# A change to a kernel

A Trainium2 kernel in Tile. Each change is traced through the code before it is run; then its result is given, and at the end why.

## The inputs

From the reference program:

~~~python
D_MODEL = 1024
BATCH = 1
SEQ = 512
DEPTH = 1
GRID_W = 64
CTX_LEN = 256
HEAD_DIM = 64
A_HEADS = 4
A_KV_HEADS = 2
A_WIDTH = A_HEADS * HEAD_DIM
A_KV_WIDTH = A_KV_HEADS * HEAD_DIM
HY_WIDTH = 256
HY_ORDER = 2
HY_IN = (HY_ORDER + 1) * HY_WIDTH
HY_BANDS = 16
HY_EMB_DIM = 1 + 2 * HY_BANDS
HY_HIDDEN = 64
HY_FILTER_CH = 2 * HY_ORDER * HY_WIDTH
HY_FAST_DECAY = 0.3
HY_SLOW_DECAY = 1.5
HY_TARGET = 1e-2
D_HEADS = 4
D_VALUE_DIM = 2 * HEAD_DIM
D_WIDTH = D_HEADS * D_VALUE_DIM
D_QK_WIDTH = D_HEADS * 2 * HEAD_DIM
MIX_WIDTH = A_WIDTH + HY_WIDTH + D_WIDTH
IN_SPLITS = (A_WIDTH, A_WIDTH + A_KV_WIDTH, A_WIDTH + 2 * A_KV_WIDTH, A_WIDTH + 2 * A_KV_WIDTH + HY_IN, A_WIDTH + 2 * A_KV_WIDTH + HY_IN + D_QK_WIDTH, A_WIDTH + 2 * A_KV_WIDTH + HY_IN + 2 * D_QK_WIDTH)
IN_WIDTH = A_WIDTH + 2 * A_KV_WIDTH + HY_IN + 2 * D_QK_WIDTH + D_WIDTH
D_FF = 2816
ROPE_THETA = 10000.0
Q_BLOCK = 128
EPS = 1e-6
kernel_name = 'hybrid_parallel_heads_flow_block'
~~~

The reference program's inputs, by name, type and shape:

~~~text
x: float32 [1, 512, 1024]
c: float32 [1, 1024]
ctx: float32 [1, 256, 1024]
c_ctx: float32 [1024]
norm1_g: float32 [1, 1024]
norm2_g: float32 [1, 1024]
w_mod: float32 [1, 1024, 6144]
b_mod: float32 [1, 6144]
w_in: float32 [1, 1024, 2816]
qn_a: float32 [1, 64]
kn_a: float32 [1, 64]
qn_d: float32 [1, 64]
kn_d: float32 [1, 64]
lam_q1: float32 [1, 64]
lam_k1: float32 [1, 64]
lam_q2: float32 [1, 64]
lam_k2: float32 [1, 64]
hy_conv_w: float32 [1, 3, 768]
hy_conv_b: float32 [1, 768]
hy_fw1: float32 [1, 33, 64]
hy_fb1: float32 [1, 64]
hy_fw2: float32 [1, 64, 64]
hy_fb2: float32 [1, 64]
hy_fw3: float32 [1, 64, 1024]
hy_fb3: float32 [1, 1024]
hy_freq: float32 [1, 64]
hy_bias: float32 [1, 2, 256]
g_out: float32 [1, 1024]
w_out: float32 [1, 1024, 1024]
w_up: float32 [1, 1024, 5632]
ffn_conv_w: float32 [1, 3, 2816]
ffn_conv_b: float32 [1, 2816]
w_down: float32 [1, 2816, 1024]
~~~

## The kernel

This version passes the check below. Parts that the changes do not touch are left out, as marked.

~~~python
import math
import numpy as np
import concourse.bass as bass
import concourse.tile as tile
from concourse import mybir
F32 = mybir.dt.float32
F32R = mybir.dt.float32r
AF = mybir.ActivationFunctionType
ALU = mybir.AluOpType
AX = mybir.AxisListType
PSUM = bass.MemoryType.PSUM
NOSYNC = mybir.DependencyInfo(mybir.DependencyClass.NoSync, mybir.DependencyReason.DATA)
P = 128
POOL_COMBINE = lambda tt: True
WO_LO = "ppppvvvv"
D_C, D_T, D_V = 1, 3, 5
LATE = 16
WO_AT = (24, 26, 28)
TAIL = (2, 0, 0, 0, 0, 0, 7, 0, 0, 2)
EVAC_A = lambda c, hh: True
D = 1024
T = 512
TC = 256
NK = D // P
FF = 2816
NFF = FF // P
EPS = 1e-6
LAM_INIT = 0.8 - 0.6 * math.exp(-0.3 * 0)
QK_SCALE = 64 ** -0.5
C_C, C_CC, C_N1, C_N2, C_HW, C_HB, C_GO, C_BM, C_FB1, C_FB2, C_FREQ, C_LAM, C_BS, NCOL = (
    0, 8, 16, 24, 32, 50, 56, 64, 96, 97, 98, 99, 103, 119)
def block_kernel(tc, x, ctxt, small, ffs, wmod1, wmod2, whyd, wqkvd, woutd, wupd, wdownd,
                 fw1d, fw2d, fw3d, hbiasd, gains, identd, zTd, decayd, dftd, coefd, roped, out, dbg=None):
    nc = tc.nc
    V, S, G, T_ = nc.vector, nc.scalar, nc.gpsimd, nc.tensor
    dma = nc.sync.dma_start
    def pool(name, bufs=1, side="left", space=None):
        kw = dict(name=name, bufs=bufs, reuse_waits="tile")
        if space is not None:
            kw["space"] = space
        else:
            kw["side"] = side
        cm = tc.tile_pool(**kw)
        p = cm.__enter__()
        p_close[id(p)] = cm
        return p
    p_close = {}
    def close(p):
        p_close.pop(id(p)).__exit__(None, None, None)
    def f(ap):
        return ap.bitcast(F32)
    def hi_of(dst, src, eng):
        if eng == "a":
            return S.copy(dst, src)
        elif eng == "v":
            V.tensor_copy(dst, src)
        else:
            G.tensor_scalar(dst, src, 1.0, 0.0, ALU.mult, ALU.add)
    def lo_of(dst, src, hi, eng):
        e = V if eng == "v" else G
        return e.tensor_tensor(dst, src, f(hi), ALU.subtract)
    def mm3(o, ah, al, bh, bl, start, stop):
        i0 = T_.matmul(o, ah, bh, start=start, stop=False)
        T_.matmul(o, ah, bl, start=False, stop=False)
        return i0, T_.matmul(o, al, bh, start=False, stop=stop)
    class Bank:
        def __init__(self, tile_):
            self.t, self.last = tile_, None
        def mm3(self, o, ah, al, bh, bl, stop):
            i0, i1 = mm3(o, ah, al, bh, bl, self.last is None, stop)
            if self.last is not None:
                tc.add_manual_dep(i0.ins, self.last.ins.name, NOSYNC, reason="order in the bank")
            self.last = i1
    cst = pool("cst")
    wp = pool("wp")
# ... lines 76 to 80 left out
    def pa(name):
        return psB.tile([P, 512], F32, tag="a", bufs=3, name=name)
    def pt(name):
        return psB.tile([P, 512], F32, tag="t", bufs=3, name=name)
    def pp(name):
        return psB.tile([P, 512], F32, tag="p", bufs=2, name=name)
    def big(name, shape=(P, 1024)):
        t = tmp.tile([P, 1024], F32, tag="b", bufs=4, name=name)
        return t
    class Stream:
        def __init__(self, pl, units, heng, leng, rb=3, hb=2, tag="w", rpl=None):
            self.pl, self.units, self.heng, self.leng = pl, units, heng, leng
            self.rb, self.hb, self.tag = rb, hb, tag
            self.rpl, self.rtag = (rpl, "wr") if rpl is not None else (pl, tag + "r")
            self.raw, self.split = {}, {}
        def load(self, i):
            if i < len(self.units) and i not in self.raw:
                r = self.rpl.tile([P, 1024], F32, tag=self.rtag, bufs=self.rb, name=f"{self.tag}r{i}")
                dma(r, self.units[i])
                self.raw[i] = r
        def prep(self, i):
            if i < len(self.units) and i not in self.split:
                self.load(i)
                r = self.raw[i]
                h = self.pl.tile([P, 1024], F32R, tag=self.tag + "h", bufs=self.hb, name=f"{self.tag}h{i}")
                l = self.pl.tile([P, 1024], F32R, tag=self.tag + "l", bufs=self.hb, name=f"{self.tag}l{i}")
                hi_of(h, r, self.heng(i))
                lo_of(l, r, h, self.leng(i))
                self.split[i] = (h, l)
        def get(self, i, ahead=None):
            a = self.hb if ahead is None else ahead
            for j in range(i, i + a):
                self.prep(j)
            for j in range(i + a, i + a + self.rb - 1):
                self.load(j)
            return self.split[i]
    fil = pool("fil", side="right")
    fil1 = pool("fil1", side="right")
    smA = fil1.tile([NCOL, P], F32, name="smA")
    dma(smA, small)
    ident = cst.tile([P, P], F32, name="ident")
    dma(ident, identd)
    zT = fil1.tile([33, T], F32, name="zT")
    dma(zT, zTd)
    fw1 = fil1.tile([33, 64], F32, name="fw1")
    dma(fw1, fw1d)
    rowt = [fil.tile([2, 512], F32, tag="rows", bufs=1, name=f"rows{n}") for n in range(3)]
    mraw = {}
    def mod1_load(*units):
        for i in units:
            mraw[i] = raw1.tile([P, 1024], F32, tag="r", bufs=7, name=f"mraw{i}")
            ins = dma(mraw[i], wmod1[i])
        return ins
    def mod1_spare(i, pl, nm, shape):
        r = pl.tile(shape, F32, tag=nm, bufs=1, name=f"mraw{i}")
        r2 = r.rearrange("p a c -> p (a c)")
        for j in range(r2.shape[1] // 1024):
            mraw[i + j] = r2[:, j * 1024:(j + 1) * 1024]
            dma(mraw[i + j], wmod1[i + j])
    mod1_load(4)
    fw2 = fil1.tile([P, 64], F32, name="fw2")
# ... lines 142 to 144 left out
    fw3 = fil1.tile([65, 1024], F32, name="fw3")
    dma(fw3, fw3d)
    mod1_load(6)
    decay = fil1.tile([P, 4, 256], F32, name="decay")
    dma(decay, decayd.rearrange("(a p) c -> p a c", p=P))
    hbias = fil.tile([1, 512], F32, name="hbias")
# ... lines 151 to 153 left out
    ones = cst.tile([P, P], F32, name="ones")
    V.memset(ones, 1.0)
    epsc = cst.tile([P, 1], F32, name="epsc")
    V.memset(epsc, EPS)
    mhalf = cst.tile([P, 64], F32, name="mhalf")
    V.memset(mhalf, -0.5)
    def rstd_of(o, ss, n, k):
        G.tensor_scalar(o, ss, 1.0 / n, EPS, ALU.mult, ALU.add)
        G.tensor_tensor(o, o, mhalf[:, :k], ALU.pow)
    cols = cst.tile([P, NCOL], F32, name="cols")
    t0 = pt("smAT")
    T_.transpose(t0[:, :NCOL], smA, ident[:NCOL, :NCOL])
    V.tensor_copy(cols, t0[:, :NCOL])
    sv = cst.tile([P, 16], F32, name="sv")
    S.activation(sv, cols[:, C_C:C_C + 16], AF.Silu)
    scol = cst.tile([P, 8, 2], F32, name="scol")
    for v in range(2):
        V.tensor_copy(scol[:, :, v], sv[:, 8 * v:8 * v + 8])
    TWO_PI = 2.0 * math.pi
# ... lines 173 to 175 left out
    MAGIC = 1.5 * 2.0 ** 23
    PI_LO = 3.1415925
    def ftmp(name):
        return fil.tile([P, 512], F32, tag="tmp", bufs=9, name=name)
    def sin_layer(dst, ps, bcol, name):
        ar, kk = ftmp(name + "a")[:, :256], ftmp(name + "k")[:, :256]
        V.tensor_scalar(ar, ps, cols[:, bcol:bcol + 1], cols[:, C_FREQ:C_FREQ + 1], ALU.add, ALU.mult)
        V.tensor_scalar(kk, ar, 1.0 / TWO_PI, MAGIC, ALU.mult, ALU.add)
        V.tensor_scalar(kk, kk, -MAGIC, None, ALU.add)
        for cw in (CW1, CW2, CW3):
            V.scalar_tensor_tensor(ar, kk, -cw, ar, ALU.mult, ALU.add)
        ins = V.tensor_scalar(ar, ar, PI_LO, -PI_LO, ALU.min, ALU.max)
        for o, i in dst:
            S.activation(o, ar[i], AF.Sin)
        return ins
    mps = pp("modc")
    def mod1_columns(n):
        for i in range(4):
            c = 8 + 8 * n + 2 * i
            T_.matmul(mps[:, c:c + 2], rowt[n][:, i * P:(i + 1) * P], ident[0:2, 0:2], start=True, stop=True)
    def mod1_steps():
        for n in range(3):
            t0 = pt(f"mod{n}")
            for k in range(8):
                w = mraw[4 + 4 * n + k // 2]
                T_.matmul(t0[0:2], scol[:, k], w[:, (k % 2) * 512:(k % 2 + 1) * 512], start=k == 0, stop=k == 7)
                if k == 1 and n:
                    mod1_columns(n - 1)
                if k == 7:
                    S.copy(rowt[n], t0[0:2])
                yield
    macc = [raw1.tile([P, 512], F32, name=f"mac{v}") for v in range(2)]
    def shift_step(u):
        for k in (2 * u, 2 * u + 1):
            r = mraw[u][:, (k % 2) * 512:(k % 2 + 1) * 512]
            for v in range(2):
                w = sv[:, 8 * v + k:8 * v + k + 1]
                if k == 0:
                    V.tensor_scalar(macc[v], r, w, None, ALU.mult)
                else:
                    ins = V.scalar_tensor_tensor(macc[v], r, w, macc[v], ALU.mult, ALU.add)
        return ins
    def shift_sums():
        for i in range(4):
            for v in range(2):
                T_.matmul(mps[:, 2 * i + v:2 * i + v + 1], macc[v][:, i * P:(i + 1) * P], ones[:, 0:1],
                          start=True, stop=True)
    mod1_run = mod1_steps()
    def mod1(n):
        for _ in range(n):
            next(mod1_run, None)
    dft = {}
    names = ("ce", "se", "co", "so", "ceT", "seT")
    def load_dft(g):
        pl, tg, bf = (raw1, "r", 7) if g < 2 else (wp, "wr", 3)
        stage = pl.tile([P, 1024], F32, tag=tg, bufs=bf, name=f"dft_{g}")
        st = stage.rearrange("p (m a f) -> p m a f", m=2, a=2)
        dma(st, dftd[2 * g:2 * g + 2].rearrange("m (a p) f -> p m a f", p=P))
        h = dfp.tile([P, 2, 2, 256], F32R, name=f"dfh{g}")
        l = dfp.tile([P, 2, 2, 256], F32R, name=f"dfl{g}")
        hi_of(h, st, "a")
        lo_of(l, st, h, "p")
        for j in range(2):
            dft[names[2 * g + j]] = (h[:, j], l[:, j])
    ss = cst.tile([P, 6], F32, name="ss1")
    sx = cst.tile([P, 2, 6], F32, name="sx1")
    rs = cst.tile([P, 6], F32, name="rs1")
    xn = {}
    def normalise(a):
        xo = big(f"xo{a}")
        dma(xo, x[a * P:(a + 1) * P, :] if a < 4 else ctxt[(a - 4) * P:(a - 3) * P, :])
        for j in range(2):
            junk = ftmp(f"xs{a}{j}") if a < 4 else hm_of(f"xs{a}{j}")
            S.activation(junk, xo[:, j * 512:(j + 1) * 512], AF.Square, accum_out=sx[:, j, a:a + 1])
        G.tensor_tensor(ss[:, a:a + 1], sx[:, 0, a:a + 1], sx[:, 1, a:a + 1], ALU.add)
        rstd_of(rs[:, a:a + 1], ss[:, a:a + 1], D, 1)
        G.tensor_scalar(xo, xo, rs[:, a:a + 1], 0.0, ALU.mult, ALU.add)
        xn[a] = xo
    A14 = dfp.tile([P, 5, 512], F32, name="A14")
    A2 = dfp.tile([P, 4, 512], F32, name="A2")
    coef = dfp.tile([P, 4, 6], F32, name="coef")
    rn = dfp.tile([P, 512], F32, name="rn")
    last = [None] * 6
    fold = {"s": {}, "d": {}}
    def fold_of(kind, i):
        src = sd[:, :, "sd".index(kind)]
        for nm, op, e in (("p", ALU.add, V), ("m", ALU.subtract, G if i else V)):
            o = ftmp(f"fp{kind}{nm}{i}")
            e.tensor_tensor(o, src[:, i], src[:, i + 2], op)
            h = fop.tile([P, 512], F32R, tag=f"fh{nm}{i}", bufs=1, name=f"fh{kind}{nm}{i}")
            l = fop.tile([P, 512], F32R, tag=f"fl{nm}{i}", bufs=1, name=f"fl{kind}{nm}{i}")
            last[0] = hi_of(h, o, "a")
            last[1] = lo_of(l, o, h, "v" if kind == "s" or nm == "p" else "p")
            fold[kind][nm, i] = (h, l)
    def transform(o, mat, m, src, parts=(1, 0)):
        mh, ml = dft[mat]
        for i in parts:
            h, l = src(i)
            mm3(o, mh[:, i, m * P:(m + 1) * P], ml[:, i, m * P:(m + 1) * P], h, l, i == 1, i == 0)
    spec = {}
    def spectrum(kind, mt, parts=(1, 0)):
# ... lines 277 to 292 left out
    def transposed(grp, dh, dl, v, hm_tile):
        n = len(grp) * P
        for k in range(NK):
            t0 = pt(f"xT{v}{k}")
            for j, a in enumerate(grp):
                T_.transpose(t0[:, j * P:(j + 1) * P], xn[a][:, k * P:(k + 1) * P], ident)
            hm = hm_tile(f"hm{v}{k}")
            if k % 2:
                last[2] = V.tensor_scalar(hm[:, :n], t0[:, :n], gs1[:, v, k:k + 1], modc[:, k, v:v + 1], ALU.mult, ALU.add)
            else:
                S.activation(hm[:, :n], t0[:, :n], AF.Identity, scale=gs1[:, v, k:k + 1], bias=modc[:, k, v:v + 1])
            last[3] = hi_of(dh[:, k], hm[:, :n], "a")
            last[4 + k % 2] = lo_of(dl[:, k], hm[:, :n], dh[:, k], "p" if k % 2 else "v")
            yield
    order = tc.manual_schedule(engines={mybir.EngineType.PE})
    order.__enter__()
    lower, upper = slice(0, 64), slice(64, P)
    t0 = pa("f1")
    for h_, sl in ((0, lower), (1, upper)):
        T_.matmul(t0[sl, :256], fw1, zT[:, h_ * 256:(h_ + 1) * 256], start=True, stop=True)
    h1 = fil1.tile([P, 256], F32, name="h1")
    sin_layer([(h1, slice(0, P))], t0[:, :256], C_FB1, "s1")
    mod1(2)
    h2 = fil1.tile([65, T], F32, name="h2")
    V.memset(h2[64:65], 1.0)
    t0 = pa("f2")
    for sl in (lower, upper):
        T_.matmul(t0[sl, :256], fw2[sl], h1[sl], start=True, stop=True)
    ins = sin_layer([(h2[0:64, :256], lower), (h2[0:64, 256:], upper)], t0[:, :256], C_FB2, "s2")
    mod1(4)
# ... lines 323 to 330 left out
    sd = fil.tile([P, 4, 2, 512], F32, name="sd")
    hf0 = fil.tile([P, 512], F32, name="hf0")
    l1 = pp("l1")
    hsum = {}
    def filter_part(a):
        hf, habs = [], []
        for d in range(2):
            t0 = pa(f"f3_{a}{d}")
            T_.matmul(t0, h2[:, a * P:(a + 1) * P], fw3[:, d * 512:(d + 1) * 512], start=True, stop=True)
            hf.append(hf0 if a == 0 and d == 0 else ftmp(f"hf{a}{d}"))
            V.tensor_tensor(hf[d].rearrange("p (o c) -> p o c", o=2), t0.rearrange("p (o c) -> p o c", o=2),
                            decay[:, a:a + 1, :].broadcast_to([P, 2, 256]), ALU.mult)
# ... lines 343 to 349 left out
    def filter_norm(n):
        T_.matmul(l1, ones, hsum[aorder[n]], start=n == 0, stop=n == 3)
    for n, a in enumerate(aorder):
        filter_part(a)
        if n < 3:
# ... lines 355 to 371 left out
    nrm = fil.tile([P, 512], F32, name="nrm")
    S.activation(nrm, l1, AF.Identity, bias=epsc)
    with tc.issue_after(last[0].ins):
        for a in (0, 1):
            normalise(a)
        mod1_load(12, 13)
        for a in (2, 3):
            normalise(a)
    loaded = mod1_load(14, 15)
    spectrum("s", 0, (1,))
# ... lines 382 to 398 left out
    modc = cst.tile([P, 16, 2], F32, name="modc")
    mv = mps[:, :32].rearrange("p (i v) -> p i v", v=2)
    V.tensor_tensor(modc, mv, cols[:, C_BS:C_BS + 16].unsqueeze(2).broadcast_to([P, 16, 2]), ALU.add)
    gs1 = cst.tile([P, 2, 8], F32, name="gs1")
# ... lines 403 to 406 left out
    hTh = hTp.tile([P, NK, T], F32R, name="hTh")
    hTl = hTp.tile([P, NK, T], F32R, name="hTl")
    hm_of = lambda name: tmp.tile([P, 512], F32, tag="hm", bufs=2, name=name)
    tr = transposed((0, 1, 2, 3), hTh, hTl, 0, ftmp)
    for n in range(NK):
        next(tr)
        if n in (1, 3, 5):
            spectrum("d", (n + 1) // 2)
    order.__exit__(None, None, None)
    hT_end = last[3], last[5]
    with tc.issue_after(last[2].ins):
# ... lines 418 to 421 left out
    cTh = cTp.tile([P, NK, TC], F32R, name="cTh")
    cTl = cTp.tile([P, NK, TC], F32R, name="cTl")
    hyp = pool("hyp", side="right")
    yhn = qk.tile([P, 4, 256], F32, tag="yhn", bufs=1, name="yhn")
    pmh = hyp.tile([P, 4, 256], F32R, tag="pmh", bufs=1, name="pmh1")
    pml = hyp.tile([P, 4, 256], F32R, tag="pml", bufs=1, name="pml1")
    xg = [hyp.tile([P, 4, 256], F32, name=f"xg{i}") for i in range(2)]
# ... lines 429 to 431 left out
    for u in range(6):
        wh, wl = shy.get(u)
        if u == 2:
            load_dft(2)
        wh, wl = (w.rearrange("p (k c) -> p k c", k=NK) for w in (wh, wl))
        part, ct = u // 2, u % 2
        o = pa(f"hy{u}")
        for k in range(NK):
            mm3(o, wh[:, k], wl[:, k], hTh[:, k], hTl[:, k], k == 0, k == NK - 1)
        ut = hyp.tile([P, T], F32, tag="ut", bufs=2, name=f"ut{u}")
# ... lines 442 to 445 left out
        fo = hyp.tile([P, T], F32, tag="fo", bufs=1, name=f"ufo{u}")
# ... lines 447 to 453 left out
        t0 = pt(f"hyT{u}")
# ... lines 455 to 469 left out
    def conv(order, pmh, pml):
        oc = slice(order * 256, (order + 1) * 256)
        PM = {"P": Bank(pp(f"P{order}")), "M": Bank(pp(f"M{order}"))}
        for mt in range(4):
# ... lines 474 to 480 left out
            t1 = hyp.tile([P, 2, 256], F32, tag="t1", bufs=2, name=f"t1{order}{mt}")
            t2 = hyp.tile([P, 2, 256], F32, tag="t2", bufs=2, name=f"t2{order}{mt}")
# ... lines 483 to 486 left out
            yh_ = hyp.tile([P, 2, 256], F32R, tag="yh", bufs=2, name=f"yh{order}{mt}")
            yl_ = hyp.tile([P, 2, 256], F32R, tag="yl", bufs=2, name=f"yl{order}{mt}")
# ... lines 489 to 496 left out
        ms = hyp.tile([P, 512], F32, tag="t1", bufs=2, name=f"ms{order}")
# ... lines 498 to 500 left out
        for a, op, e in ((0, ALU.add, V), (2, ALU.subtract, G)):
            t = hyp.tile([P, 512], F32, tag="t2", bufs=2, name=f"pm{order}{a}")
            V.tensor_tensor(t, PM["P"].t, ms, op)
# ... lines 504 to 506 left out
    pmh2 = hyp.tile([P, 4, 256], F32R, tag="pmh", bufs=1, name="pmh2")
    pml2 = hyp.tile([P, 4, 256], F32R, tag="pml", bufs=1, name="pml2")
    fl = lambda t, a: t[:, a:a + 2].rearrange("p a c -> p (a c)")
    for a, op in ((0, ALU.add), (2, ALU.subtract)):
        t = hyp.tile([P, 512], F32, tag="t2", bufs=2, name=f"zf{a}")
# ... lines 512 to 515 left out
    ssh = cst.tile([P, 4], F32, name="ssh")
    for a in range(4):
        t = hyp.tile([P, 512], F32, tag="t1", bufs=2, name=f"yhsq{a}")
        S.activation(t[:, :256], yhn[:, a], AF.Square, accum_out=ssh[:, a:a + 1])
    rsh = cst.tile([P, 4], F32, name="rsh")
# ... lines 521 to 528 left out
    qd = qk.tile([P, 4, 512], F32, tag="qd", bufs=1, name="qd")
    qa = qk.tile([P, 4, 256], F32, tag="qa", bufs=1, name="qa")
    kd = [vy.tile([P, 6, 256], F32, tag=f"kd{i}", bufs=1, name=f"kd{i}") for i in range(2)]
    ka = vy.tile([P, 6, P], F32, name="ka")
    gbc = tmp.tile([P, 4, 64], F32, name="gbc")
    for i in range(4):
        dma(gbc[:, i, :], gains[i:i + 1, :].broadcast_to([P, 64]))
    rope = tmp.tile([P, 2, 4, 64], F32, name="rope")
    dma(rope, roped.rearrange("s (a p) d -> p s a d", p=P))
    def tables(i):
        a = tmp.tile([P, 4, 64], F32, tag="cg", bufs=2, name=f"cg{i}")
        b = tmp.tile([P, 4, 64], F32, tag="sg", bufs=2, name=f"sg{i}")
        gb = gbc[:, i:i + 1, :].broadcast_to([P, 4, 64])
        with tc.issue_after(hT_end[1].ins):
            G.tensor_tensor(a, rope[:, 0], gb, ALU.mult)
            G.tensor_tensor(b, rope[:, 1], gb, ALU.mult)
        return a, b
    QADD = G
    def y_tile(name):
        return yp.tile([P, 2, T], F32R, tag="y", bufs=8, name=name)
    def rows_of(t, n):
        return t.rearrange("p a c -> p (a c)")[:, :n]
    def stack_q(name, tiles, ps, early, res):
        t0 = ps("qT" + name)
        for tt in range(4):
            T_.transpose(t0[:, tt * P:(tt + 1) * P], tiles(tt), ident)
        if early:
            qhl, qs = y_tile("qhl" + name), y_tile("qs" + name)
        else:
            qhl = att.tile([P, 2, T], F32R, tag="qhl", bufs=1, name="qhl" + name)
            qs = att.tile([P, 2, T], F32R, tag="qs", bufs=2, name="qs" + name)
        qh, ql = qhl[:, 0], qhl[:, 1]
        hi_of(qh, t0, "a")
        yield
        lo_of(ql, t0, qh, "v")
        dma(f(qs[0:64, 0]), f(qh[0:64]))
        dma(f(qs[64:P, 0]), f(ql[0:64]))
# ... lines 566 to 569 left out
    def stack_k(name, tiles, ps, early, res):
        if early:
            kh, kl, *ks = (rows_of(y_tile(f"{n}{name}"), 768) for n in ("kh", "kl", "ks0", "ks1"))
        else:
            kh = att.tile([P, 768], F32R, tag="kh", bufs=1, name="kh" + name)
            kl = att.tile([P, 768], F32R, tag="kl", bufs=2, name="kl" + name)
            ks = att.tile([P, 2, 768], F32R, tag="ks", bufs=2, name="ks" + name)
            ks = [ks[:, 0], ks[:, 1]]
        for half in range(2):
            t0 = ps(f"kT{half}" + name)
            for i in range(3):
                T_.transpose(t0[:, i * P:(i + 1) * P], tiles(3 * half + i), ident)
            sl = slice(half * 384, half * 384 + 384)
            hi_of(kh[:, sl], t0[:, :384], "a")
            yield
            lo_of(kl[:, sl], t0[:, :384], kh[:, sl], "v")
            if half:
                for j in range(2):
                    for half in range(2):
                        dma(f(ks[j][64 * half:64 * half + 64]), f(kh[64 * j:64 * j + 64]))
                res["k"] = ks, kl
            yield
    jobs = [("d", h) for h in range(4)] + [("a", b) for b in range(2)]
    prepared = [{} for _ in jobs]
    def prepare(i, ps, early=False):
        kind, h = jobs[i]
        if kind == "d":
            yield from stack_q(f"d{h}", lambda tt: qd[:, tt, h * P:(h + 1) * P], ps, early, prepared[i])
            yield from stack_k(f"d{h}", lambda kt: kd[h // 2][:, kt, (h % 2) * P:(h % 2 + 1) * P], ps, early, prepared[i])
        else:
            yield from stack_q(f"a{h}", lambda tt: qa[:, tt, h * P:(h + 1) * P], ps, early, prepared[i])
            if h == 0:
                yield from stack_k("a", lambda kt: ka[:, kt], ps, early, prepared[i])
            else:
                prepared[i]["k"] = prepared[i - 1]["k"]
    nlam = cst.tile([P, 1], F32, name="nlam")
    lp = cst.tile([P, 4], F32, name="lp")
    V.tensor_tensor(lp[:, 0:1], cols[:, C_LAM:C_LAM + 1], cols[:, C_LAM + 1:C_LAM + 2], ALU.mult)
    V.tensor_tensor(lp[:, 1:2], cols[:, C_LAM + 2:C_LAM + 3], cols[:, C_LAM + 3:C_LAM + 4], ALU.mult)
    t0 = pt("lamps")
    T_.matmul(t0[:, :2], ones, lp[:, 0:2], start=True, stop=True)
    V.tensor_copy(lp[:, 0:2], t0[:, :2])
    V.memset(lp[:, 2:4], math.e)
# ... lines 613 to 617 left out
    mcol = cst.tile([P, 4, 8], F32, name="mcol")
    m2s = {"n": 0, "pl": m2, "end": 3 * NK}
    def mod2_step():
        if "due" in m2s:
# ... lines 622 to 625 left out
        m2s["n"] = n + 1
        g, k = n // NK, n % NK
        r = m2s["pl"].tile([P, D], F32, tag="mr", bufs=2, name=f"mraw{g}{k}")
        dma(r, wmod2[g, k])
        if k == 0:
            m2s["a"] = m2s["pl"].tile([P, D], F32, tag="ma", bufs=1, name=f"macc{g}")
            V.tensor_scalar(m2s["a"], r, sv[:, 0:1], None, ALU.mult)
        else:
            V.scalar_tensor_tensor(m2s["a"], r, sv[:, k:k + 1], m2s["a"], ALU.mult, ALU.add)
        if k == NK - 1:
            def due(a=m2s["a"]):
                t0 = m2s["ps"](f"mc{g}")
                for i in range(NK):
                    T_.matmul(t0[:, 2 * i:2 * i + 2], a[:, i * P:(i + 1) * P], ones[:, 0:2], start=True, stop=True)
                V.tensor_tensor(mcol[:, g], t0[:, 0:16:2], cols[:, C_BM + 8 * g:C_BM + 8 * g + 8], ALU.add)
            m2s["due"] = due
    m2s["ps"] = pt
# ... lines 643 to 647 left out
    for ci, ch in enumerate(corder):
# ... lines 649 to 654 left out
        for u in range(2):
            for _ in range(MOD2[ci]):
                mod2_step()
            wh, wl = squ.get(2 * ci + u)
            wh, wl = (w.rearrange("p (k c) -> p k c", k=4) for w in (wh, wl))
            for b, bank in enumerate(banks):
                th, tl = (hTh, hTl) if b < 2 else (cTh, cTl)
                for j in range(2):
                    tt = (2 * b + j) if b < 2 else j
                    sl = slice(tt * P, (tt + 1) * P)
                    for kk in range(4):
                        k = 4 * u + kk
                        bank.mm3(bank.t[:, j * 256:(j + 1) * 256], th[:, k, sl], tl[:, k, sl], wh[:, kk], wl[:, kk],
                                 j == 1 and k == NK - 1)
        for b, bank in enumerate(banks):
            bank = bank.t
# ... lines 671 to 674 left out
            if ch in (0, 1, 2, 3, 4, 5):
# ... lines 676 to 679 left out
                src = bv[:, :, :ngr, :]
                if ti not in tabs:
                    tabs[ti] = tables(ti)
                t512 = lambda nm: big(f"{nm}{ch}{b}")[:, :2 * ngr * 64].rearrange("p (j g d) -> p j g d", j=2, g=ngr)
                sq = t512("sq")
                S.activation(sq, src, AF.Square)
                s8 = tmp.tile([P, 2, ngr], F32, tag="s8", bufs=2, name=f"s8{ch}{b}")
                V.tensor_reduce(s8, sq, AX.X, ALU.add)
                r8 = tmp.tile([P, 2, ngr], F32, tag="r8", bufs=2, name=f"r8{ch}{b}")
# ... lines 689 to 713 left out
            if ch == 5:
                if b == 0:
                    for i in range(2):
                        t = vy.tile([P, 6, P], F32, name=f"va{i}")
                        G.memset(t, 0.0)
                        Vt.append(t)
                for i in range(2):
                    cs = slice(128 + 64 * i, 192 + 64 * i)
                    S.copy(Vt[i][:, kt0:kt0 + 2, 64 * i:64 * i + 64], b2[:, :, cs])
            if ch >= 6:
                if b == 0:
                    Vt += [vy.tile([P, 6, P], F32, tag=f"vd{ch}{i}", bufs=1, name=f"vd{ch}{i}") for i in range(2)]
                for i in range(2):
                    t = Vt[2 + 2 * (ch - 6) + i]
                    cs = slice(i * P, (i + 1) * P)
                    hi_of(t[:, kt0:kt0 + 2, :], b2[:, :, cs], "v" if i else "a")
    while m2s["n"] < m2s["end"] or "due" in m2s:
        mod2_step()
    close(m2)
# ... lines 733 to 736 left out
    psC = pool("psC", space=PSUM)
    att = pool("att")
    def ps_y(name):
        return psC.tile([P, 512], F32, tag="y", bufs=1, name=name)
    def ps_t(name):
        return psC.tile([P, 512], F32, tag="t", bufs=3, name=name)
    def ps_s(name):
        return psC.tile([P, 1024], F32, tag="s", bufs=2, name=name)
    def scores(name, qs, ks, kl, j, tt):
        s = ps_s("s" + name)
        ql = qs[:, j, tt * P:(tt + 1) * P]
        hr = slice(64 * j, 64 * j + 64)
        for c0, c1 in ((0, 512), (512, 768)):
            T_.matmul(s[:, c0:c1], ql, ks[j][:, c0:c1], start=True, stop=False)
            T_.matmul(s[:, c0:c1], qs[hr, j, tt * P:(tt + 1) * P], kl[hr, c0:c1], start=False, stop=True)
        return s
    def exp_of(name, s, stat):
        mx = att.tile([P, 1], F32, tag="mx", bufs=4, name="mx" + name)
        V.tensor_reduce(mx, s[:, :768], AX.X, ALU.max, negate=True)
        p_ = att.tile([P, 768], F32, tag="p", bufs=8, name="p" + name)
        S.activation(p_, s[:, :768], AF.Exp, bias=mx, scale=1.0, accum_out=stat)
        return p_
    va_split = []
    def split_va():
        for j in range(2):
            t = vy.tile([P, 2, 6, P], F32R, tag=f"kd{j}", bufs=1, name=f"vas{j}")
            hi_of(t[:, 0], Vt[j], "a")
            yield
            lo_of(t[:, 1], Vt[j], t[:, 0], "p")
            va_split.append(t)
            yield
    def at_tiles(m, kind, name):
        at = att.tile([P, 6, 256], F32R if kind == "a" else F32, tag="at", bufs=3, name="at" + name)
        if kind == "d":
            return at, None
        return at, [vy.tile([P, 3, 256], F32R, tag=f"vd{6 + m % 2}{i}", bufs=1, name=f"al{i}{name}") for i in range(2)]
    def natural(name, ysb):
        t0 = ps_t("yn" + name)
        for tt in range(4):
            T_.transpose(t0[:, tt * P:(tt + 1) * P], ysb[:, tt * P:(tt + 1) * P], ident)
        return t0
    def y3(name):
        return att.tile([P, 512], F32, tag="y3", bufs=3, name=name)
    Y = [None] * 8
    def y_out(slot, name, yn, rev=False):
        t0 = ps_t("yT" + name)
        for tt in range(4):
            T_.transpose(t0[:, tt * P:(tt + 1) * P], yn(tt), ident)
        yt = y_tile(f"Y{slot}")
        gc = cols[:, C_GO + slot:C_GO + slot + 1]
        parts = ((slice(0, 256), yt[:, 0, :256], yt[:, 1, :256]),
                 (slice(256, 512), yt[:, 0, 256:][:, ::-1], yt[:, 1, 256:][:, ::-1])) if rev else \
            ((slice(0, 512), yt[:, 0], yt[:, 1]),)
        for sl, h, l in parts:
            S.activation(h, t0[:, sl], AF.Copy, scale=gc)
        yield
        for sl, h, l in parts:
            V.scalar_tensor_tensor(l, t0[:, sl], gc, f(h), ALU.mult, ALU.subtract)
        Y[slot] = yt
        yield
    def finish_d(h, yps, rr):
# ... lines 798 to 806 left out
        s4 = att.tile([P, 3, 4], F32, tag="s4", bufs=2, name=f"s4d{h}")
# ... lines 808 to 817 left out
    sta = att.tile([P, 4, 4], F32, name="sta")
    rra = att.tile([P, 4, 4], F32, name="rra")
    sa = att.tile([P, 3, 4], F32, name="sa")
    yna = {}
    def finish_a(b, yps):
# ... lines 823 to 828 left out
        yn = att.tile([P, 4, 2, 64], F32, name=f"yna{b}")
# ... lines 830 to 847 left out
    steps = []
    for i, (kind, h) in enumerate(jobs):
        if kind == "d":
            steps += [(i, kind, h, tt, None) for tt in range(4)]
# ... lines 852 to 854 left out
    def front(n, jj):
        i, kind, h, tt, j = steps[n]
        qs, (ks, kl) = prepared[i]["q"], prepared[i]["k"]
        nm = f"{kind}{h}{tt}{j}{jj}"
        if kind == "a":
            if jj:
                return lambda: []
            s = scores(nm, qs, ks, kl, j, tt)
            return lambda: [exp_of(nm, s, sta[:, tt, 2 * h + j:2 * h + j + 1])]
        if tt == 0 and jj == 0:
            state["st", i] = att.tile([P, 4, 2], F32, tag="st", bufs=2, name=f"std{h}")
            state["rr", i] = att.tile([P, 4, 2], F32, tag="rr", bufs=3, name=f"rrd{h}")
        st = state["st", i]
        s = scores(nm, qs, ks, kl, jj, tt)
        return lambda: [exp_of(nm, s, st[:, tt, jj:jj + 1])]
    def combine(n, pj):
        i, kind, h, tt, j = steps[n]
# ... lines 872 to 876 left out
        ml = att.tile([P, 1], F32, tag="ml", bufs=4, name=f"ml{nm}")
# ... lines 878 to 883 left out
    def transposes(n, p_, hh):
        i, kind, h, tt, j = steps[n]
        nm = f"{kind}{h}{tt}{j}{hh}"
        if tt % 2 == 0 and hh == 0:
            state["at", n // 2] = at_tiles(n // 2, kind, nm)
        at, al = state["at", n // 2]
        sl = slice((tt % 2) * P, (tt % 2 + 1) * P)
        t0 = ps_t("T" + nm)
        for i in range(3):
            T_.transpose(t0[:, i * P:(i + 1) * P], p_[:, (3 * hh + i) * P:(3 * hh + i + 1) * P], ident)
        tv = t0[:, :384].rearrange("p (i q) -> p i q", i=3)
        hi = at[:, 3 * hh:3 * hh + 3, sl]
        hi_of(hi, tv, "a")
        if al:
            later.append(lambda: lo_of(al[hh][:, :, sl], tv, hi, "v"))
    def values(n):
        i, kind, h, tt, j = steps[n]
        hf_ = tt // 2
        at, al = state["at", n // 2]
        if ("y", i) not in state:
            state["y", i] = ps_y(f"y{kind}{h}")
        yps = state["y", i]
        o = yps[:, hf_ * 256:(hf_ + 1) * 256]
        for kt in range(3 * (tt % 2), 3 * (tt % 2) + 3):
            if kind == "d":
                T_.matmul(o, Vt[2 + h][:, kt], at[:, kt], start=kt == 0, stop=kt == 5)
            else:
                v = va_split[j]
                state["last"] = mm3(o, v[:, 0, kt], v[:, 1, kt], at[:, kt], al[kt // 3][:, kt % 3],
                                    j == 0 and kt == 0, j == 1 and kt == 5)[1]
        if tt % 2 and hf_ == 1 and j != 0:
            start(finish_d(h, yps, state["rr", i]) if kind == "d" else finish_a(h, yps))
    running = []
    later = []
    waiting = {}
    def start(g):
        running.append(g)
    def advance():
        for g in list(running):
            try:
                next(g)
            except StopIteration:
                running.remove(g)
    wo = {}
    po = {}
    korder = (4, 5, 6, 7, 2, 3, 0, 1)
    def wo_unit(n_):
        r = wp.tile([P, D], F32, tag="wr", bufs=3, name=f"or{n_}")
        dma(r, woutd[n_])
        if n_ in (2, 7):
            pl, tg, bf = wx, "x", 1
        elif n_ in (3, 4):
            pl, tg, bf = dp, "o", 2
        else:
            pl, tg, bf = wp, "w", 2
        h = pl.tile([P, D], F32R, tag=tg + "h", bufs=bf, name=f"oh{n_}")
        l = pl.tile([P, D], F32R, tag=tg + "l", bufs=bf, name=f"ol{n_}")
        hi_of(h, r, "a")
        lo_of(l, r, h, WO_LO[n_])
        wo[n_] = h.rearrange("p (k c) -> p k c", k=2), l.rearrange("p (k c) -> p k c", k=2)
    def po_of(tt, n):
        return po[tt // 2, n][:, (tt % 2) * 512:(tt % 2 + 1) * 512]
    def accumulate(tt, n, i0, i1):
        if (tt // 2, n) not in po:
            po[tt // 2, n] = ps_s(f"o{tt}{n}")
        sl = slice(tt * P, (tt + 1) * P)
        for i in range(i0, i1):
            wh, wl = wo[4 * n + i // 2]
            y = Y[korder[i]]
            mm3(po_of(tt, n), y[:, 0, sl], y[:, 1, sl], wh[:, i % 2], wl[:, i % 2], i == 0, i == 7)
    held = {}
    n = 0
    on = lambda d: 0 <= n - d < len(steps)
    E_ = mybir.EngineType
    order = tc.manual_schedule(engines={E_.PE, E_.DVE, E_.Activation})
    order.__enter__()
    while n < len(steps) + D_V:
        if n in WO_AT:
            wo_unit(WO_AT.index(n))
        if n in (0, 4, 8, 12, 18):
            start(prepare((0, 4, 8, 12, 18).index(n) + 1, ps_t))
        if n == 13:
            start(split_va())
        if n in (6, 7):
            b = n - 6
            start(y_out(2 + b, f"h{b}", lambda tt, b=b: yhn[:, tt, b * P:(b + 1) * P], rev=True))
        late = n >= LATE
        if late:
            if on(D_T):
                for hh in range(2):
                    transposes(n - D_T, held[n - D_T][0], hh)
                held.pop(n - D_T)
            if n - 1 in waiting:
                held[n - 1] = waiting.pop(n - 1)()
            if on(D_C):
                combine(n - D_C, held[n - D_C])
            while later:
                later.pop(0)()
            advance()
# ... lines 983 to 1001 left out
    for cnt in TAIL:
        for tt, i in fill[:cnt]:
            accumulate(tt, 0, i, i + 1)
        del fill[:cnt]
        advance()
    while running:
        advance()
    for tt, i in fill:
        accumulate(tt, 0, i, i + 1)
    order.__exit__(None, None, None)
    gs2 = cst.tile([P, 8], F32, name="gs2")
    V.scalar_tensor_tensor(gs2, mcol[:, 2], 1.0, cols[:, C_N2:C_N2 + 8], ALU.add, ALU.mult)
    close(att)
    close(vy)
    x1p = pool("x1p")
    h2p = pool("h2p")
    up_ = pool("up")
    dp = pool("dp")
    x1 = x1p.tile([P, 4, D], F32, name="x1")
    h2h = h2p.tile([P, NK, T], F32R, name="h2h")
    h2l = h2p.tile([P, NK, T], F32R, name="h2l")
    for n_ in range(3, 8):
        wo_unit(n_)
    for tt in range(4):
        dma(x1[:, tt], x[tt * P:(tt + 1) * P, :])
    mrow = x1p.tile([P, D], F32, name="mrow")
    def spread(i, pst):
        for n in range(2):
            t0 = pst(f"mr{i}{n}")
            for k in range(4):
                src = mcol[:, 3 * i, 4 * n + k:4 * n + k + 1].broadcast_to([P, P])
                T_.transpose(t0[:, k * P:(k + 1) * P], src, ident)
            S.copy(mrow[:, n * 512:(n + 1) * 512], t0)
    spread(0, ps_t)
    ss2 = cst.tile([P, 3, 4], F32, name="ss2")
    rs2 = cst.tile([P, 4], F32, name="rs2")
    xn2 = {}
    def project(tt, n, i0=0):
        accumulate(tt, n, i0, 8)
        o, ns = po_of(tt, n), slice(n * 512, (n + 1) * 512)
        t = dp.tile([P, 512], F32, tag="ot", bufs=2, name=f"ot{tt}{n}")
        V.tensor_tensor(t, o, mrow[:, ns], ALU.mult)
        V.tensor_tensor(x1[:, tt, ns], x1[:, tt, ns], t, ALU.add)
        S.activation(t, x1[:, tt, ns], AF.Square, accum_out=ss2[:, n, tt:tt + 1])
        if n:
            V.tensor_tensor(ss2[:, 2, tt:tt + 1], ss2[:, 0, tt:tt + 1], ss2[:, 1, tt:tt + 1], ALU.add)
            rstd_of(rs2[:, tt:tt + 1], ss2[:, 2, tt:tt + 1], D, 1)
            xo = dp.tile([P, D], F32, tag="xo2", bufs=2, name=f"xo2{tt}")
            S.activation(xo[:, :512], x1[:, tt, :512], AF.Copy, scale=rs2[:, tt:tt + 1])
            V.tensor_scalar(xo[:, 512:], x1[:, tt, 512:], rs2[:, tt:tt + 1], None, ALU.mult)
            xn2[tt] = xo
    def modulate2(pair):
        hs = slice(pair * 256, pair * 256 + 256)
        for k in range(NK):
            t0 = ps_t(f"xT2{pair}{k}")[:, :256]
            for j in range(2):
                T_.transpose(t0[:, j * P:(j + 1) * P], xn2[2 * pair + j][:, k * P:(k + 1) * P], ident)
            hm = dp.tile([P, 256], F32, tag="hm2", bufs=2, name=f"hm2{pair}{k}")
            V.tensor_scalar(hm, t0, gs2[:, k:k + 1], mcol[:, 1, k:k + 1], ALU.mult, ALU.add)
            hi_of(h2h[:, k, hs], hm, "a")
            lo_of(h2l[:, k, hs], hm, h2h[:, k, hs], "v")
    HB = 4
    su = Stream(up_, [wupd[i] for i in range(2 * NFF)], lambda i: "a", lambda i: "p" if i < 4 else "v", rb=3, hb=HB, tag="u", rpl=wp)
    def pair_of(i):
        if i % 2:
            return ps_t(f"ua{i}"), ps_t(f"uv{i}")
        t = ps_s(f"u{i}")
        return t[:, :512], t[:, 512:]
    def up(i, w_, o, sl):
        wh, wl = (w.rearrange("p (k c) -> p k c", k=NK) for w in su.get(2 * i + w_, 3))
        for k in range(NK):
            mm3(o[:, sl], wh[:, k], wl[:, k], h2h[:, k, sl], h2l[:, k, sl], k == 0, k == NK - 1)
    for tt in range(4):
        project(tt, 0, 6)
    project(0, 1)
    project(1, 1)
    modulate2(0)
    project(2, 1)
    project(3, 1)
    halves = {}
    for i in range(2):
        halves[i] = pair_of(i)
        for w_ in range(2):
            up(i, w_, halves[i][w_], slice(0, 256))
    modulate2(1)
    close(dp)
    close(wx)
    close(yp)
    close(qk)
    ep = pool("ep")
    smB = ep.tile([88, P], F32, name="smB")
    dma(smB, ffs)
    fcol = ep.tile([P, 88], F32, name="fcol")
    gT = ep.tile([P, NFF, T], F32, name="gT")
    t0 = ps_y("smBT")
    T_.transpose(t0[:, :88], smB, ident[:88, :88])
    V.tensor_copy(fcol, t0[:, :88])
    m2s["pl"], m2s["ps"], m2s["end"] = ep, ps_y, 4 * NK
    for i in range(NFF):
        if 2 <= i < 20 and i % 2 == 0:
            mod2_step()
        if i == 20:
            spread(1, ps_y)
        oa, ov = halves[i] if i < 2 else pair_of(i)
        for w_, o in enumerate((oa, ov)):
            up(i, w_, o, slice(256, 512) if i < 2 else slice(0, 512))
        wc = lambda j: fcol[:, 22 * j + i:22 * j + i + 1]
        t = ep.tile([P, T], F32, tag="ga", bufs=2, name=f"ga{i}")
        S.activation(t, oa, AF.Identity, bias=wc(3), scale=wc(1))
        V.scalar_tensor_tensor(t[:, 1:], oa[:, :-1], wc(0), t[:, 1:], ALU.mult, ALU.add)
        V.scalar_tensor_tensor(t[:, :-1], oa[:, 1:], wc(2), t[:, :-1], ALU.mult, ALU.add)
        ge = ep.tile([P, T], F32, tag="ge", bufs=2, name=f"ge{i}")
        S.activation(ge, t, AF.Gelu_apprx_tanh)
        V.tensor_tensor(gT[:, i], ge, ov, ALU.mult)
    close(psC)
    psF = pool("psF", space=PSUM)
    acc = [psF.tile([P, 512], F32, name=f"dn{i}") for i in range(8)]
    sd = Stream(up_, [wdownd[i] for i in range(NFF)], lambda i: "a", lambda i: "v", rb=3, hb=HB, tag="u", rpl=wp)
    gs = {}
    def gsplit(k):
        if k not in gs:
            gh = ep.tile([P, T], F32R, tag="gh", bufs=HB, name=f"gh{k}")
            gl = ep.tile([P, T], F32R, tag="gl", bufs=HB, name=f"gl{k}")
            hi_of(gh, gT[:, k], "a")
            lo_of(gl, gT[:, k], gh, "v")
            gs[k] = (gh, gl)
        return gs[k]
    def down(k, tt, n):
        wh, wl = sd.get(k, 3 if k < NFF - 4 else 1)
        gh, gl = gsplit(k)
        sl = slice(tt * P, (tt + 1) * P)
        ns = slice(n * 512, (n + 1) * 512)
        mm3(acc[2 * tt + n], gh[:, sl], gl[:, sl], wh[:, ns], wl[:, ns], k == 0, k == NFF - 1)
    LAST = 4
    for k in range(NFF - LAST):
        for tt in range(4):
# ... lines 1138 to 1142 left out
    for tt in range(4):
        for n in range(2):
            for k in range(NFF - LAST, NFF):
                down(k, tt, n)
            ns = slice(n * 512, (n + 1) * 512)
            t = ep.tile([P, T], F32, tag="ga", bufs=2, name=f"fo{tt}{n}")
            V.tensor_tensor(t, acc[2 * tt + n], mrow[:, ns], ALU.mult)
# ... lines 1150 to 1194 left out
def _constants():
    f4 = np.float32
    n = 512
    order = np.concatenate([np.arange(256), np.arange(511, 255, -1)])
    pos = np.arange(n, dtype=f4)
    t = (pos / f4(n - 1))[:, None]
# ... lines 1201 to 1203 left out
    z = np.concatenate([t, np.cos(bw.astype(np.float64)), -np.sin(bw.astype(np.float64))], axis=-1).astype(f4)
    zT = z[order].T
    max_decay, min_decay = math.log(1e-2) / 0.3, math.log(1e-2) / 1.5
    deltas = np.linspace(min_decay, max_decay, 256, dtype=f4)
    decay = np.exp((-t * np.abs(deltas)).astype(np.float64)).astype(f4)[order]
    tt = (2 * np.arange(256) + 1)[:, None].astype(np.float64)
    j = np.arange(256)[None].astype(np.float64)
# ... lines 1211 to 1220 left out
    cl = np.tile(np.arange(64, dtype=f4), 8)
# ... lines 1222 to 1224 left out
    rope = np.stack([np.repeat(cs, 2, axis=1), np.stack([sn, -sn], axis=-1).reshape(512, 64)]).astype(f4)
    ident = np.eye(128, dtype=f4)
    return [np.ascontiguousarray(a.astype(f4)) for a in (ident, zT, decay, dft, coef, rope)]
def kernel(**inputs):
    import concourse.bacc as bacc
# ... lines 1230 to 1232 left out
    for n, a in enumerate(_lay_out(inputs)):
        arrays[f"in{n}_dram"] = a
        args.append(nc.dram_tensor(f"in{n}_dram", a.shape, F32, kind="ExternalInput").ap())
    o = nc.dram_tensor("out_dram", (T, D), F32, kind="ExternalOutput").ap()
# ... lines 1237 to 1241 left out
~~~

## The check

Each version is built for the chip and then run in the instruction-level simulator with its race detector on. The run must end, and the outputs must be finite and agree with the reference within bounds. A version can fail by a data race, a semaphore race, a deadlock, NaN or inf, wrong values, a read of memory that it has not written, or a refusal by the build. The simulator fills memory that was never written with NaN and refuses most reads of bytes that still belong to an earlier tile. Tile gives a tile its slot at its first write; tiles of one tag take their slots in the order in which the code first writes them, while other ready work may be reordered; a deadlock over slots is found when the kernel is built.

## Change 1, to the kernel above

~~~diff
--- before.py
+++ after.py
@@ -15,6 +15,7 @@
 WO_LO = "ppppvvvv"
 D_C, D_T, D_V = 1, 3, 5
 LATE = 16
+UP_AT, UP_AHEAD, UP_NEXT = 6, 3, 5
 WO_AT = (24, 26, 28)
 TAIL = (2, 0, 0, 0, 0, 0, 7, 0, 0, 2)
 EVAC_A = lambda c, hh: True
@@ -942,10 +943,14 @@
         lo_of(l, r, h, WO_LO[n_])
         wo[n_] = h.rearrange("p (k c) -> p k c", k=2), l.rearrange("p (k c) -> p k c", k=2)
     def po_of(tt, n):
-        return po[tt // 2, n][:, (tt % 2) * 512:(tt % 2 + 1) * 512]
+        if (tt, n) not in po:
+            if (tt, n) in ((0, 1), (1, 1)):
+                po[tt, n] = (ps_y, ps_t)[tt](f"o{tt}{n}")
+            else:
+                o = ps_s(f"o{tt}{n}")
+                po[tt, n], po[tt + 1, n] = o[:, :512], o[:, 512:]
+        return po[tt, n]
     def accumulate(tt, n, i0, i1):
-        if (tt // 2, n) not in po:
-            po[tt // 2, n] = ps_s(f"o{tt}{n}")
         sl = slice(tt * P, (tt + 1) * P)
         for i in range(i0, i1):
             wh, wl = wo[4 * n + i // 2]
@@ -1036,8 +1041,7 @@
     ss2 = cst.tile([P, 3, 4], F32, name="ss2")
     rs2 = cst.tile([P, 4], F32, name="rs2")
     xn2 = {}
-    def project(tt, n, i0=0):
-        accumulate(tt, n, i0, 8)
+    def project(tt, n):
         o, ns = po_of(tt, n), slice(n * 512, (n + 1) * 512)
         t = dp.tile([P, 512], F32, tag="ot", bufs=2, name=f"ot{tt}{n}")
         V.tensor_tensor(t, o, mrow[:, ns], ALU.mult)
@@ -1050,16 +1054,15 @@
             S.activation(xo[:, :512], x1[:, tt, :512], AF.Copy, scale=rs2[:, tt:tt + 1])
             V.tensor_scalar(xo[:, 512:], x1[:, tt, 512:], rs2[:, tt:tt + 1], None, ALU.mult)
             xn2[tt] = xo
-    def modulate2(pair):
+    def modulate2(pair, k):
         hs = slice(pair * 256, pair * 256 + 256)
-        for k in range(NK):
-            t0 = ps_t(f"xT2{pair}{k}")[:, :256]
-            for j in range(2):
-                T_.transpose(t0[:, j * P:(j + 1) * P], xn2[2 * pair + j][:, k * P:(k + 1) * P], ident)
-            hm = dp.tile([P, 256], F32, tag="hm2", bufs=2, name=f"hm2{pair}{k}")
-            V.tensor_scalar(hm, t0, gs2[:, k:k + 1], mcol[:, 1, k:k + 1], ALU.mult, ALU.add)
-            hi_of(h2h[:, k, hs], hm, "a")
-            lo_of(h2l[:, k, hs], hm, h2h[:, k, hs], "v")
+        t0 = ps_t(f"xT2{pair}{k}")[:, :256]
+        for j in range(2):
+            T_.transpose(t0[:, j * P:(j + 1) * P], xn2[2 * pair + j][:, k * P:(k + 1) * P], ident)
+        hm = dp.tile([P, 256], F32, tag="hm2", bufs=2, name=f"hm2{pair}{k}")
+        V.tensor_scalar(hm, t0, gs2[:, k:k + 1], mcol[:, 1, k:k + 1], ALU.mult, ALU.add)
+        hi_of(h2h[:, k, hs], hm, "a")
+        lo_of(h2l[:, k, hs], hm, h2h[:, k, hs], "v")
     HB = 4
     su = Stream(up_, [wupd[i] for i in range(2 * NFF)], lambda i: "a", lambda i: "p" if i < 4 else "v", rb=3, hb=HB, tag="u", rpl=wp)
     def pair_of(i):
@@ -1067,23 +1070,44 @@
             return ps_t(f"ua{i}"), ps_t(f"uv{i}")
         t = ps_s(f"u{i}")
         return t[:, :512], t[:, 512:]
-    def up(i, w_, o, sl):
+    def up(i, w_, o, sl, ks=range(NK)):
         wh, wl = (w.rearrange("p (k c) -> p k c", k=NK) for w in su.get(2 * i + w_, 3))
+        for k in ks:
+            mm3(o[:, sl], wh[:, k], wl[:, k], h2h[:, k, sl], h2l[:, k, sl], k == 0, k == NK - 1)
+    order = tc.manual_schedule(engines={E_.PE})
+    order.__enter__()
+    for tt in range(4):
+        accumulate(tt, 0, 6, 8)
+        project(tt, 0)
+        if tt == 0:
+            spread(0, ps_t)
+    for tt in range(3):
+        accumulate(tt, 1, 0, 8)
+        project(tt, 1)
+    halves = {0: pair_of(0)}
+    k2 = 0
+    for i in range(8):
+        accumulate(3, 1, i, i + 1)
+        if i >= UP_AT:
+            modulate2(0, k2)
+            k2 += 1
+    project(3, 1)
+    halves[1] = ps_t("ua1"), ps_y("uv1")
+    for pair in range(2):
+        hs = slice(pair * 256, pair * 256 + 256)
+        k3 = 0
         for k in range(NK):
-            mm3(o[:, sl], wh[:, k], wl[:, k], h2h[:, k, sl], h2l[:, k, sl], k == 0, k == NK - 1)
-    for tt in range(4):
-        project(tt, 0, 6)
-    project(0, 1)
-    project(1, 1)
-    modulate2(0)
-    project(2, 1)
-    project(3, 1)
-    halves = {}
-    for i in range(2):
-        halves[i] = pair_of(i)
-        for w_ in range(2):
-            up(i, w_, halves[i][w_], slice(0, 256))
-    modulate2(1)
+            while k2 < min(k + UP_AHEAD, NK):
+                modulate2(pair, k2)
+                k2 += 1
+            for i in range(2):
+                for w_ in range(2):
+                    up(i, w_, halves[i][w_], hs, (k,))
+            if pair == 0 and k >= UP_NEXT:
+                modulate2(1, k3)
+                k3 += 1
+        k2 = k3
+    order.__exit__(None, None, None)
     close(dp)
     close(wx)
     close(yp)
@@ -1103,8 +1127,9 @@
         if i == 20:
             spread(1, ps_y)
         oa, ov = halves[i] if i < 2 else pair_of(i)
-        for w_, o in enumerate((oa, ov)):
-            up(i, w_, o, slice(256, 512) if i < 2 else slice(0, 512))
+        if i >= 2:
+            for w_, o in enumerate((oa, ov)):
+                up(i, w_, o, slice(0, T))
         wc = lambda j: fcol[:, 22 * j + i:22 * j + i + 1]
         t = ep.tile([P, T], F32, tag="ga", bufs=2, name=f"ga{i}")
         S.activation(t, oa, AF.Identity, bias=wc(3), scale=wc(1))
~~~

### Trace

1. Hunks in order.
 - Constants `UP_AT, UP_AHEAD, UP_NEXT = 6, 3, 5` are added.
 - `po_of` now allocates and is keyed by `(tt, n)`. `(0,1)` goes to `ps_y`, `(1,1)` to `ps_t`, and the others go in pairs to `ps_s`.
 - `accumulate` loses its allocation.
 - `project` loses its `accumulate` call and the `i0` argument.
 - `modulate2` handles one `k` per call.
 - `up` takes `ks`.
 - The sequence after attention is rewritten under a manual PE order. A `spread(0, ps_t)` is added, and `halves[1]` becomes `ps_t("ua1"), ps_y("uv1")`.
 - In the FF loop, `up` is skipped for i < 2.
 - Pool tags touched: PSUM y (1 slot), t (3), s (2), and SBUF `xo2`, `hm2`, `uh/ul`, `wr`.

2. PSUM inventory of `psC`: y is 512 fp32 x 1 = 1 bank, t is 3 banks, s is 1024 fp32 x 2 = 4 banks. That makes all 8, so no spare bank exists for any tag.

3. `po_of` for n = 0: the first call with tt = 0 makes `o00` and sets `po[0,0]` and `po[1,0]`. tt = 2 makes `o20`. Would a first call with tt = 1 set `po[1,0]` and `po[2,0]` wrongly? That depends on the order of `fill`, which lies in the omitted lines 983-1001. It cannot be settled from the printed lines. Each 512-column half is one full bank, so the `start` of one tt never clears bits of another.

4. s tag, in order of first write: `o00`, `o20`, `o21`, `u0`. `o21` needs `o00`, which is released by `project(0,0)` and `project(1,0)`. `u0` needs `o20`, released by `project(2,0)` and `project(3,0)`. All four projects precede `accumulate(2,1,...)` in the code and depend on nothing later. Closed for s.

5. `spread(0, ps_t)`: the diff leaves the earlier call standing just above `ss2 = cst.tile`, and a second call follows `project(0,0)`. Does `project(0,0)` read an unwritten `mrow`? No, the earlier call writes it. The second one rewrites the same values from `mcol[:, 0]` after the tracked read by VectorE. It is redundant only. Its repeated tile names match what the passing code has in `up_`, where `su` and `sd` both name `uh0`, so the builder accepts repeated names.

6. t tag: `o11` takes one slot and is read by `project(1,1)`. `xT200` and `xT201` come at i = 6, 7, then `xT202` at k = 0 (k2 = 2 < min(3, 8)), then `ua1` at its first matmul. After that two slots rotate for the remaining `xT2` tiles, each freed by its `V.tensor_scalar` into `hm`. There is no cycle here.

7. Counting `k2` and `k3`. Pair 0, k = 0: `modulate2(0,2)`. k = 5: `modulate2(0,7)`, and then `k >= UP_NEXT` gives `modulate2(1,0)`. k = 6 and 7 give (1,1) and (1,2), so k3 = 3. Pair 1 starts with k2 = 3: k = 0 adds nothing, k = 1 adds (1,3), and k = 5 adds (1,7). Every `h2h[:, k, hs]` is written before `up` reads that k. Columns 0-255 are finished at k = 7 of pair 0 before pair 1's `start` clears the bank's bits. That start clears bits, not data, as the Trainium skill says on its PSUM page, so the finished sums stay.

8. `xo2` has 2 slots. `project(2,1)` now writes `xo22` in code before any `modulate2(0,...)`. Is that a cycle? `xo22` waits for the transposes of `xn2[0]`, the last of which is `modulate2(0,7)`. Those need xn2[0], xn2[1], the t slots and the PE work written before them, none of which needs `xo22`. VectorE and ScalarE are outside this manual order, so the blocked write to `xo22` need not stand in front of the `hm` work. The PE first needs `xn2[2]` at `modulate2(1,0)`, after (0,7). No cycle follows from data or slots.

9. `su` at k = 0: `get(0,3)` preps 0-2, `get(1,3)` preps 3, `get(2,3)` preps 4, `get(3,3)` preps 5. With HB = 4, `uh4` waits for `uh0`, whose last reader is `up(0,0)` at pair 1, k = 7. PE needs only units 0-3 until then, and they stay split. Closed.

10. y tag, with one slot. In order of first write after attention: `o01` in `accumulate(0,1,0,8)`, then `uv1` at `up(1,1)` for pair 0, k = 0, then `smBT` in the unchanged line `t0 = ps_y("smBT")`. `o01` is freed by `project(0,1)`. What frees `uv1`? Its last accessor is the FF loop at i = 1: `V.tensor_tensor(gT[:, i], ge, ov, ALU.mult)` with `ov = uv1`.

11. Following that accessor back: `ge` comes from `S.activation(ge, t, AF.Gelu_apprx_tanh)`, and `t` from `S.activation(t, oa, AF.Identity, bias=wc(3), scale=wc(1))`. `wc` is a column of `fcol`. The only writer of `fcol` is `V.tensor_copy(fcol, t0[:, :88])`, which reads `smBT`. `smBT` is first written by `T_.transpose(t0[:, :88], smB, ident[:88, :88])`, and that needs the y slot held by `uv1`.
 So: `smBT` slot -> release of `uv1` -> gT multiply at i = 1 -> `ge` -> `t` -> `fcol` -> `smBT`. The loop is closed.

12. Could `smBT` slip in ahead of `uv1`? Tiles of one tag are first written in code order, and all `up(1,1,...)` calls stand before `smBT` in the code. Before the change `uv1` came from `ps_t`, so y was free at that point. No printed hunk touches the `smBT` line. The cycle holds on every schedule.

13. Remaining place: `if i >= 2` around `up` is consistent, since both halves of i = 0, 1 were computed. The unwritten-range question for `oa[:, 1:]` closes with pair 1.

14. Weighing: the cycle through the single y slot is certain and is found while slots are assigned, before any simulation. The `fill` order in step 3 is only an unknown. The build should report a deadlock over PSUM tag "y" at `smBT`.

Verdict before the run: it deadlocks (chance of passing: 3 in 100).

### Result

The version deadlocked.

~~~text
DeadlockException: Deadlock detected!
Tile smBT_5024 (needed by I-5025, InstMatmult from kernel.py::1121) is waiting for a slot of tag 'y' of pool 'psC' (bufs=1); all of that tag's slots are held by uv1_4681.
Tile u4_5185 (needed by I-5192, InstMatmult from kernel.py::64) is waiting for a slot of tag 's' of pool 'psC' (bufs=2); all of that tag's slots are held by u0_4631, u2_5045.
Tile ua5_5253 (needed by I-5261, InstMatmult from kernel.py::64) is waiting for a slot of tag 't' of pool 'psC' (bufs=3); all of that tag's slots are held by ua1_4680, ua3_5113, uv3_5114.
Tile uh12_5255 (needed by I-5257, InstTensorCopy from kernel.py::55) is waiting for a slot of tag 'uh' of pool 'up' (bufs=4); all of that tag's slots are held by uh10_5186, uh11_5216, uh8_5115, uh9_5145.
Tile ur15_5289 (needed by I-5290, InstDMACopy from kernel.py::100) is waiting for a slot of tag 'wr' of pool 'wp' (bufs=3); all of that tag's slots are held by ur12_5190, ur13_5220, ur14_5259.
If the tiles on a line above must be live at the same time, raise bufs= for their tag or give some of them another tag.
  line 1262, in kernel: with tile.TileContext(nc, schedule_with_timeline_sim=True) as tc:
~~~

## Trying a fix

Steps 10 to 12 found it: smBT_5024, needed by I-5025, waits for tag 'y' of psC (bufs=1), which uv1_4681 holds. The u4, ua5, uh12 and ur15 lines queue behind it. `smBT` needs a slot that does not wait for `fcol`; tag 't' rotates two beside ua1_4680.

~~~diff
--- before.py
+++ after.py
@@ -1118,5 +1118,5 @@
     fcol = ep.tile([P, 88], F32, name="fcol")
     gT = ep.tile([P, NFF, T], F32, name="gT")
-    t0 = ps_y("smBT")
+    t0 = ps_t("smBT")
     T_.transpose(t0[:, :88], smB, ident[:88, :88])
     V.tensor_copy(fcol, t0[:, :88])
~~~

In tag 't', `ua1` keeps one of three slots; `smBT` takes one freed by an `xT2` tile and returns it after the copy to `fcol`, so `ua3` and `uv3` can follow. That copy lets i = 1 release `uv1` before `mc3` and `spread(1, ps_y)` need 'y'. No bank is added. The left-out order of `fill`, and races or values that the deadlock kept from running, are the remaining risks; they look small. Chance of passing: 88 in 100.

The patched version passed the check.

The run confirms that `smBT` on tag "t" cures the fault for the check, and that no race or wrong value lay behind the deadlock there; no chip ran the patch. Every part of the change stays. What is given up is the separate slot: `smBT` now shares the "t" slots with the `xT2` tiles. The second `spread(0, ps_t)`, which rewrites the same `mrow`, could be dropped.

## Why change 1 failed

The rule comes from the check's text: first writes within a tag follow code order. A tile also waits until a slot of its tag is released, so with one slot no use of the earlier tile may depend on the later tile. Before the change `pair_of(1)` took `uv1` from `ps_t`, which left "y" free for `smBT`.

On a chip. The build stops while the instructions are being ordered, so no program exists and nothing reaches a chip.

The trace in hindsight. The forecast of the trace was right, and steps 10 to 12 decided it. The recount agrees: 1 + 3 + 4 = 8 banks, k3 = 3, and (1,3) to (1,7) at k = 1 to 5.

Step 3 left open the order of `fill`, which lies in left-out lines. The patched version keeps the same `po_of` and passed, so that doubt did no harm. It also keeps the second `spread(0, ps_t)`, which step 5 called redundant, and the check raised nothing against it.

To carry over. When a change moves a long-lived tile to another tag, in PSUM or in SBUF, find the later tile of that tag that has to wait for its slot; with one slot this is the next tile in code order. Check whether any use of the moved tile depends on that later tile, also through unchanged lines such as the load of a constant column.
